# A change to a kernel

A Trainium2 kernel in raw Bass. Each change is traced through the code before it is run; then its result is given, and at the end why.

## The inputs

From the reference program:

~~~python
D_MODEL = 1024
BATCH = 1
SEQ = 512
DEPTH = 2
CHUNK = 64
Q_BLOCK = 128
A_WIDTH = D_MODEL // 2
CONV_WIDTH = 31
B_WIDTH = D_MODEL // 2
LRU_BLOCKS = 8
LRU_BLOCK_DIM = B_WIDTH // LRU_BLOCKS
LRU_CONV_WIDTH = 4
LRU_C = 8.0
IN_WIDTH = 2 * A_WIDTH + 2 * B_WIDTH
DIFF_HEADS = D_MODEL // 128
DIFF_HEAD_DIM = 64
DIFF_V_DIM = 2 * DIFF_HEAD_DIM
QK_WIDTH = DIFF_HEADS * 2 * DIFF_HEAD_DIM
V_WIDTH = DIFF_HEADS * DIFF_V_DIM
ROPE_THETA = 10000.0
D_FF = ((8 * D_MODEL // 3 + 255) // 256) * 256
LN_EPS = 1e-5
DN_ALPHA = (2 * DEPTH) ** 0.25
DN_BETA = (8 * DEPTH) ** -0.25
N_EVEN = (DEPTH + 1) // 2
N_ODD = DEPTH // 2
NEG_INF = -1e30
HEAD_DIM = 64
H_SB = 4
H_FOX = 4
H_MLA = 4
H_DIL = 4
N_HEADS_OUT = H_SB + H_FOX + H_MLA + H_DIL
D_MIX = N_HEADS_OUT * HEAD_DIM
MLA_Q_LORA = 256
MLA_KV_LORA = 128
MLA_NOPE = 64
MLA_ROPE = 32
MLA_V = HEAD_DIM
DIL_BRANCHES = ((128, 1), (512, 4), (2048, 16))
N_BR = len(DIL_BRANCHES)
N_SB = 3 * H_SB * HEAD_DIM
N_GROUPS = 4
TOP_K = 2
def setup_inputs(seed=0):
    out = dict(first_inputs(seed))
    for name, value in second_inputs(seed + 1).items():
        if name != "x":
            out[name + "_2"] = value
    return out
def setup_inputs(seed=0):
    import zlib
    import numpy as np
    out = dict(_drawn_inputs(seed))
    spreads = {}
    factors = {'even_b_in': 3.58,
     'even_conv_b': 4.077,
     'even_cnorm_g': 5.371,
     'even_cnorm_b': 6.999,
     'even_lru_conv_b': 3.647,
     'even_b_a': 42.303,
     'even_b_x': 33.098,
     'odd_subln_g': 5.683,
     'b_forget_2': 8.0,
     'g_cq_2': 8.0,
     'g_ckv_2': 5.064,
     'g_head_2': 3.994,
     'b_group_2': 23.966,
     'b_expert_2': 8.0}
    for name, (base, spread) in spreads.items():
        noise = np.random.default_rng([zlib.crc32(name.encode()), seed]).standard_normal(out[name].shape)
        drawn = base * np.exp(spread * noise) if base else spread * noise
        out[name] = __import__('jax').numpy.asarray(drawn.astype(out[name].dtype))
    for name, factor in factors.items():
        out[name] = (out[name] * factor).astype(out[name].dtype)
    return out
~~~

## The kernel

This version passes the check below. Parts that the changes do not touch are left out, as marked.

~~~python
from contextlib import ExitStack, contextmanager
import numpy as np
# ... lines 3 to 8 stand in the diff
AX = mybir.AxisListType
P = 128
T = 512
D = 1024
DT = D // P
QB = T // P
DEPTH = 2
FF = 2816
FT = FF // P
AT = 4
CONV = 31
LCONV = 4
HEADS1 = 8
ALPHA = (2 * DEPTH) ** 0.25
# ... lines 23 to 26 left out
EXPERTS = 16
# ... lines 28 to 34 stand in the diff
DIL_K, SB_K, FOX_K = 12, 18, 20
DIL_V, SB_V, FOX_V = 22, 28, 30
CKV, MISC = 32, 33
W_IN2_GROUPS = 9
MLA_Q, MLA_KV, FOX_C = 0, 12, 22
HID, GATE = 0, 4
ROPE0, ROPE1 = 64, 96
M_BAND, M_TRI, M_MOD4, M_MOD16, M_CHUNK, M_STRICT, M_KEEP = 0, 128, 256, 768, 1280, 1408, 1536
M_COLS = 1664
C_ID, C_ONE, C_HALF, C_ROT, C_ROTM = 0, 128, 256, 384, 512
# ... lines 45 to 51 left out
def columns(table):
    at, out = 0, {}
# ... lines 54 to 59 left out
class Counts:
    def __init__(self, eng):
        self.eng, self.n, self.turns = eng, {}, []
    def of(self, event, scale=1, more=0):
        total = self.n.get(event, 0) * scale + more
        for reg, per in self.turns:
            if per.get(event):
                total = reg * (per[event] * scale) + total
        return total
    def add(self, event, k=1):
        self.n[event] = self.n.get(event, 0) + k
    @contextmanager
    def loop(self, turns, per):
        before = dict(self.n)
        with self.eng.Fori(0, turns) as i:
            self.turns.append((i, per))
            yield i
            self.turns.pop()
        for event in self.n:
            assert self.n[event] - before.get(event, 0) in (0, per.get(event, 0)), (event, self.n, before, per)
        self.n = {e: before.get(e, 0) + turns * per.get(e, 0) for e in {**self.n, **per}}
def steps_of(kind):
    plan = []
    for qb in range(QB):
        if kind == "dil":
            lo = max(qb - 1, 0)
# ... lines 86 to 90 left out
        else:
            rows = {"sb": 64, "fox": 66, "mla": 96}[kind]
# ... lines 93 to 99 left out
def t_turns(kind):
    values = 3 if kind == "dil" else 1
    return 2 * (values + sum(-(-len(blocks_of(kind, s)) // 4) for s in steps_of(kind)))
PAIR = {"steps": 2 * QB}
STAGED = {"dil": 9, "diff": 3, "sb": 3, "fox": 7, "mla": 4}
def build(nc, a, out):
    es = ExitStack()
    with es:
        def sb(name, *shape, dt=F32):
            return es.enter_context(nc.sbuf_tensor("sb_" + name, list(shape), dt))
# ... lines 110 to 132 stand in the diff
        rec = shared[:, :, :].rearrange("p a t -> p (a t)")[:, 0:AT * 520].rearrange("p (j t) -> p j t", t=520)
# ... lines 134 to 137 left out
        ps = es.enter_context(nc.psum_tensor("ps", [P, 8, T], F32))
# ... lines 139 to 144 stand in the diff
        layer_in = sem("layer_in")
        gates_in = sem("gates_in")
        sg_ready = sem("sg_ready")
        norm_sum = sem("norm_sum")
        norm_dev = sem("norm_dev")
        norm_sq = sem("norm_sq")
        norm_var = sem("norm_var")
        norm_inv = sem("norm_inv")
        norm_rstd = sem("norm_rstd")
        norm_out = sem("norm_out")
        rot_full = [sem(f"rot_full{b}") for b in range(2)]
        rot_free = [sem(f"rot_free{b}") for b in range(2)]
        staged = [sem(f"staged{b}") for b in range(2)]
        scored = sem("scored")
        kept = sem("kept")
        max_ready = sem("max_ready")
        exp_done = sem("exp_done")
        p_ready = sem("p_ready")
        o_full = sem("o_full")
        o_free = sem("o_free")
        t_full = sem("t_full")
        t_free = sem("t_free")
        fox_rows = sem("fox_rows")
        kept_gate = sem("kept_gate")
        route_in = sem("route_in")
        route_exp = sem("route_exp")
        spread_in = sem("spread_in")
        spread_full = [sem(f"spread_full{b}") for b in range(2)]
        spread_free = [sem(f"spread_free{b}") for b in range(2)]
        out_done = sem("out_done")
        ENGINES = 3
        def settle(e):
            e.sem_inc(settled, 1)
        def phase_wait(e, c):
# ... lines 179 to 184 stand in the diff
            phase_wait(e, c)
# ... lines 186 to 213 stand in the diff
                    m = e.matmul(ps[:, 4, :], avg, data(j), start=j == 0, stop=j == n - 1)
# ... lines 215 to 225 left out
        def norm_dve(e, c, data, n, width, eps, centred=False, each=False, scaled=None):
# ... lines 227 to 232 left out
            for g in range(n if each else 1):
# ... lines 234 to 243 left out
                for j in [g] if each else range(n):
                    if scaled:
                        e.scalar_tensor_tensor(data(j), data(j), scaled(j), row, ALU.mult, ALU.mult)
                    else:
                        e.tensor_tensor(data(j), data(j), row, ALU.mult).then_inc(norm_out, 1)
        def norm_act(e, c, data, n, centred=False, each=False, final=None):
# ... lines 250 to 264 left out
        def x_tile(j):
            return x[:, j, :]
        def o_tile(j):
            return o[:, j, :]
        def affine(params, gain, shift):
            def final(e, j, src):
                e.activation(x[:, j, :], src(j), ACT.Identity, bias=params[:, shift + j:shift + j + 1],
                             scale=params[:, gain + j:gain + j + 1])
# ... lines 273 to 443 left out
        def attend_dve(e, c, kind, pairs, o_first):
# ... lines 445 to 450 left out
            with c.loop(pairs, per_turn(kind)) as i:
                for what, t in order(kind):
# ... lines 453 to 471 left out
                    elif what == "head":
# ... lines 473 to 479 left out
                        for s, seg in enumerate(segs):
                            col = 4 + s if kind == "dil" else s
# ... lines 482 to 518 left out
        def route_dve(e, c):
# ... lines 520 to 554 left out
            e.tensor_tensor(route[:, :, RW:RW + 1], route[:, :, RMAX + 1:RMAX + 2], route[:, :, RMAX:RMAX + 1],
                            ALU.subtract).then_inc(route_in, 1)
# ... lines 557 to 600 left out
        def spread_pe(e, c):
            for k in range(EXPERTS):
                e.wait_ge(spread_in, c.of("spread", 2, k + 1))
                e.wait_ge(spread_free[k % 2], c.of("spread", 1, k // 2 + 1))
# ... lines 605 to 609 left out
        def spread_act(e, c):
            for k in range(EXPERTS):
                e.wait_ge(spread_full[k % 2], c.of("spread", 1, k // 2 + 1))
                e.copy(big[:, GATE + k, :], ps[:, 1 + k % 2, :]).then_inc(spread_free[k % 2], 1)
            c.add("spread", EXPERTS // 2)
        block = es.enter_context(nc.Block())
# ... lines 616 to 622 stand in the diff
        def _(e):
            c = Counts(e)
            def load(dst, src, s):
# ... lines 626 to 632 stand in the diff
            load(masks[:, :], a["masks"], const_in)
# ... lines 634 to 646 left out
            with c.loop(LAYERS2, LAYER) as l:
# ... lines 648 to 660 left out
                e.wait_ge(fox_rows, c.of("fox", 8 * 16, 8 * 16))
# ... lines 662 to 668 left out
                load_tiles(e, c, 2, lambda i, b: a["w_out2"][l, i * RING + b], DT * P)
# ... lines 670 to 682 stand in the diff
            phase_wait(e, c)
            load(out, x[:, :, :], out_done)
            e.wait_ge(out_done, 16)
        @block.tensor
# ... lines 687 to 706 stand in the diff
                for g in range(2):
                    m = e.matmul(ps[:, 4 * g + j, :], gates_w[:, AT * g + j, :], big[:, 12 + j, :], start=True, stop=True)
                m.then_inc(sg_ready, 1)
# ... lines 710 to 720 stand in the diff
            attend_pe(e, c, "diff", HEADS1 // 2)
# ... lines 722 to 728 stand in the diff
            with c.loop(LAYERS2, LAYER) as l:
# ... lines 730 to 736 stand in the diff
# ... lines 737 to 739 left out
# ... lines 740 to 747 stand in the diff
# ... lines 748 to 751 left out
# ... lines 752 to 783 stand in the diff
                ln(o_tile)
        @block.scalar
        def _(e):
            c = Counts(e)
            e.sem_inc(exp_done, SETS)
            def ln(data, params, gain, shift):
                f = affine(params, gain, shift)
                norm_act(e, c, data, DT, centred=True, final=lambda e, j: f(e, j, data))
# ... lines 792 to 810 stand in the diff
            e.activation(small[:, 8:12], p1[:, COL1["lam"]:COL1["lam"] + AT], ACT.Abs)
            e.drain()
# ... lines 813 to 825 stand in the diff
            for j in range(AT):
# ... lines 827 to 835 left out
            norm_act(e, c, lambda j: big[:, 8 + j, :], AT, centred=True,
# ... lines 837 to 848 stand in the diff
            attend_act(e, c, "diff", HEADS1 // 2)
# ... lines 850 to 871 stand in the diff
# ... lines 872 to 881 left out
                e.activation(g, g, ACT.Ln, bias=1.0).then_inc(kept_gate, 1)
# ... lines 883 to 886 left out
# ... lines 887 to 892 stand in the diff
                attend_act(e, c, "fox", 2)
                attend_act(e, c, "sb", 2)
# ... lines 895 to 915 stand in the diff
        def _(e):
            c = Counts(e)
            def ln(data):
                norm_dve(e, c, data, DT, D, LN_EPS, centred=True)
# ... lines 920 to 950 stand in the diff
            def taps(src, width, weights, bias, dst):
                for j in range(AT):
                    e.tensor_scalar(dst(j), src(j, 0), col(weights, j), col(bias, j), ALU.mult, ALU.add)
                for k in range(1, width):
                    e.drain()
                    for j in range(AT):
                        e.scalar_tensor_tensor(dst(j), src(j, k), col(weights, AT * k + j), dst(j), ALU.mult, ALU.add)
# ... lines 958 to 972 stand in the diff
# ... lines 973 to 1000 left out
            for j in range(AT):
                e.tensor_tensor_scan(root[:, j, :], h[:, j, :], gi[:, j, :], 0.0, ALU.mult, ALU.add)
# ... lines 1003 to 1013 stand in the diff
            attend_dve(e, c, "diff", HEADS1 // 2, 0)
# ... lines 1015 to 1035 stand in the diff
                phase(e, c)
# ... lines 1037 to 1043 left out
                e.wait_ge(kept_gate, c.of("fox", 1, 1))
# ... lines 1045 to 1049 left out
                e.memset(big[64:65, FOX_C, :], 1.0)
# ... lines 1051 to 1059 stand in the diff
                rope_dve(e, c, 2, cosm, sinm, lambda i, b: i * 2 + (MLA_Q + b))
# ... lines 1061 to 1065 left out
                phase(e, c)
# ... lines 1067 to 1093 stand in the diff
    r = np.zeros((P, P), np.float32)
    for start, width in rows:
        half = width // 2
# ... lines 1097 to 1100 left out
def constants():
# ... lines 1102 to 1127 left out
    tabs[ROPE0:ROPE1, 2, :], tabs[ROPE0:ROPE1, 3, :] = np.tile(cos, (2, 1)), np.tile(sin, (2, 1))
    return masks, consts, tabs
def by_tile(w, cols=P):
    *lead, k, n = w.shape
    m = len(lead)
# ... lines 1133 to 1138 stand in the diff
    return np.ascontiguousarray(np.concatenate(parts, axis=1))
def lay_out(i):
# ... lines 1141 to 1144 left out
    b_in = g["even_b_in"][0].reshape(16, P)[order].reshape(-1)
    gates = np.zeros((P, 2 * AT, P), np.float32)
# ... lines 1147 to 1158 left out
    at = {"sb": 0, "fox": 768, "f": 1536, "cq": 1540, "ckv": 1796, "kr": 1924, "dil": 1956}
# ... lines 1160 to 1176 left out
    return {
# ... lines 1178 to 1184 stand in the diff
    }
# ... lines 1186 to 1196 left out
~~~

## The check

Each version is built for the chip and then run in the instruction-level simulator with its race detector on. The run must end, and the outputs must be finite and agree with the reference within bounds. A version can fail by a data race, a semaphore race, a deadlock, NaN or inf, wrong values, a read of memory that it has not written, or a refusal by the build. The simulator fills memory that was never written with NaN and refuses most reads of bytes that still belong to an earlier tile. The race detector takes semaphore waits and drains, with what follows from them, as order. Queue order serves between TensorE's matmuls and transposes, except in the row-tile case below; on another engine it does not order a compute instruction's write after an earlier compute instruction's read, whatever the distance. It also counts as data races, when nothing orders them, two engines on one PSUM bank and 32-partition quadrant, reads included; two matmuls from different row tiles of one tiling mode into one bank and quadrant; and two Pool instructions in which different Q7 cores both read or both write the same 16 partitions, the cores being counted from each operand's start partition. A wait on an engine's compute instruction covers its earlier compute instructions. Most reads of SBUF or PSUM bytes last written under another tensor's name are refused, padding included.

## Change 1, to the kernel above

~~~diff
--- before.py
+++ after.py
@@ -3,6 +3,7 @@
 import concourse.bass as bass
 from concourse import mybir
 F32 = mybir.dt.float32
+F32R = mybir.dt.float32r
 U32 = mybir.dt.uint32
 ALU = mybir.AluOpType
 ACT = mybir.ActivationFunctionType
@@ -28,7 +29,7 @@
 GROUPS = 4
 ET = 4
 RING = 4
-SLOT = FT * P
+SLOT = FT * P // 2
 BIG = 34
 LAYERS2 = 2
 DIL_Q, SB_Q, FOX_Q, CQ = 0, 6, 8, 10
@@ -110,23 +111,39 @@
         def sem(name):
             return es.enter_context(nc.semaphore(name))
         x = sb("x", P, DT, T)
-        o = sb("o", P, DT, T)
-        big = sb("big", P, BIG, T)
-        shared = sb("shared", P, 10, T)
         ring = sb("ring", P, RING, SLOT)
+        w_hi = sb("w_hi", P, 2, SLOT, dt=F32R)
+        w_lo = sb("w_lo", P, 2, SLOT, dt=F32R)
         tabs = sb("tabs", P, 4, T)
         masks = sb("masks", P, M_COLS)
         consts = sb("consts", P, C_COLS)
         p1 = sb("p1", P, NP1)
         p2 = sb("p2", P, NP2)
-        probs = sb("probs", P, 2, 1280)
-        probs_t = sb("probs_t", P, 10, P)
-        scan = sb("scan", P, T)
-        vtok = sb("vtok", P, 1024)
         stat = sb("stat", P, 2, 16)
         small = sb("small", P, 40)
         route = sb("route", P, QB, 96)
         picks = sb("picks", P, QB, 8, dt=U32)
+        arena = es.enter_context(nc.sbuf_tensor("arena", [P, 2560 + 1280 + 512 + 1024 + (BIG + 10 + DT) * T], F32))
+        base = nc.sbuf_base - 4 * arena.shape[1]
+        def at(name, offset, *shape, dt=F32):
+            return nc.alloc_sbuf_tensor_at("at_" + name, list(shape), dt, offset=base + 4 * offset)
+        probs = at("probs", 0, P, 2, 1280)
+        probs_t = at("probs_t", 2560, P, 10, P)
+        scan = at("scan", 3840, P, T)
+        vtok = at("vtok", 4352, P, 1024)
+        big_at = 5376
+        big = at("big", big_at, P, BIG, T)
+        shared_at = big_at + BIG * T
+        shared = at("shared", shared_at, P, 10, T)
+        o_at = shared_at + 10 * T
+        o = at("o", o_at, P, DT, T)
+        h_hi = at("h_hi", 0, P, FT, T, dt=F32R)
+        h_lo = at("h_lo", FT * T, P, FT, T, dt=F32R)
+        h_raw = shared[:, 0:2, :]
+        high = (at("high_hi", shared_at + 2 * T, P, DT, T, dt=F32R), at("high_lo", o_at, P, DT, T, dt=F32R))
+        low = (at("low_hi", big_at + 16 * T, P, DT, T, dt=F32R), at("low_lo", big_at + 24 * T, P, DT, T, dt=F32R))
+        eh_hi = at("eh_hi", shared_at + 2 * T, P, ET, T, dt=F32R)
+        eh_lo = at("eh_lo", shared_at + 6 * T, P, ET, T, dt=F32R)
         sq = shared
         st_q, st_k, st_v = shared[:, 0:3, :], shared[:, 3:6, :], shared[:, 6:9, :]
         u_buf = o[:, :, :].rearrange("p a t -> p (a t)")[:, 0:AT * 544].rearrange("p (j t) -> p j t", t=544)
@@ -139,6 +156,11 @@
         w_full = [sem(f"w_full{b}") for b in range(RING)]
         tile_done = [sem(f"tile_done{b}") for b in range(RING)]
         bank_free = [sem(f"bank_free{b}") for b in range(RING)]
+        hi_done = [sem(f"hi_done{b}") for b in range(RING)]
+        slot_split = [sem(f"slot_split{b}") for b in range(RING)]
+        act_hi = sem("act_hi")
+        act_split = sem("act_split")
+        hid_done = sem("hid_done")
         phase_done = sem("phase_done")
         const_in = sem("const_in")
         settled = sem("settled")
@@ -179,6 +201,7 @@
             e.wait_ge(phase_done, c.of("phase", ENGINES))
             settle(e)
         def phase(e, c):
+            settle(e)
             e.drain()
             e.sem_inc(phase_done, 1)
             c.add("phase")
@@ -186,28 +209,118 @@
         def load_tiles(e, c, groups, srcs, width):
             with c.loop(groups, {"group": 1}) as i:
                 for b in range(RING):
-                    e.wait_ge(tile_done[b], c.of("group", 1, 1))
+                    e.wait_ge(slot_split[b], c.of("group", 1, 1))
                     src = srcs(i, b)
                     e.dma_start(ring[:, b, 0:width], src).then_inc(w_full[b], 16)
                 c.add("group")
-        def mul_tiles(e, c, groups, kt, rhs, rows=P):
+        def split_act(e, c, width, b, ahead):
+            e.wait_ge(w_full[b], c.of("group", 16, 16 + 16 * ahead))
+            e.activation(w_hi[:, b % 2, 0:width], ring[:, b, 0:width], ACT.Copy).then_inc(hi_done[b], 1)
+        def split_dve(e, c, width, b, ahead):
+            e.wait_ge(hi_done[b], c.of("group", 1, 1 + ahead))
+            e.tensor_tensor(w_lo[:, b % 2, 0:width], ring[:, b, 0:width], w_hi[:, b % 2, 0:width].bitcast(F32),
+                            ALU.subtract).then_inc(slot_split[b], 1)
+        def take_tiles(e, c, groups, split, width, take, start=True, end=True, loop=True):
+            def group(i, last):
+                for b in range(RING):
+                    e.wait_ge(tile_done[b], c.of("group", 1, 2))
+                    m = take(i, b)
+                    if m is not None:
+                        m.then_inc(bank_free[b], 1)
+                    if b < 2 or not last:
+                        split(e, c, width, (b + 2) % RING, b // 2)
+                c.add("group")
+            if start:
+                for b in range(2):
+                    split(e, c, width, b, 0)
+            turns = groups - 1 if end else groups
+            if turns > 1 and loop:
+                with c.loop(turns, {"group": 1}) as i:
+                    group(i, False)
+            else:
+                for i in range(turns):
+                    group(i, False)
+            if end:
+                group(groups - 1, True)
+        def hidden_tiles(e, c, split, take):
+            for b in range(2):
+                split(e, c, DT * P, b, 0)
+            def group(i, last):
+                for b in range(RING):
+                    e.wait_ge(tile_done[b], c.of("group", 1, 2))
+                    m = take(i, b)
+                    if m is not None:
+                        m.then_inc(bank_free[b], 1)
+                    if b < 2 or not last:
+                        split(e, c, DT * P, (b + 2) % RING, b // 2)
+                c.add("group")
+            with c.loop(FT // 2 - 1, {"group": 1, "hidden": 2}) as i:
+                group(i, False)
+            group(FT // 2 - 1, True)
+        def expert_tiles(e, c, split, take):
+            def group(k, g, last):
+                width = DT * P if g < 2 else ET * P
+                ahead = DT * P if g in (0, 3) else ET * P
+                for b in range(RING):
+                    e.wait_ge(tile_done[b], c.of("group", 1, 2))
+                    m = take(k, g, b)
+                    if m is not None:
+                        m.then_inc(bank_free[b], 1)
+                    if b < 2:
+                        split(e, c, width, b + 2, 0)
+                    elif not last:
+                        split(e, c, ahead, b - 2, 1)
+                c.add("group")
+            for b in range(2):
+                split(e, c, DT * P, b, 0)
+            with c.loop(EXPERTS - 1, {"group": 4, "hidden": ET}) as k:
+                for g in range(4):
+                    group(k, g, False)
+            for g in range(4):
+                group(EXPERTS - 1, g, g == 3)
+        def mul3(e, out_, k, cols, b, rhs_hi, rhs_lo, start, stop):
+            hi, lo = w_hi[:, b % 2, k * cols:(k + 1) * cols], w_lo[:, b % 2, k * cols:(k + 1) * cols]
+            e.matmul(out_, hi, rhs_hi, start=start, stop=False)
+            e.matmul(out_, hi, rhs_lo, start=False, stop=False)
+            return e.matmul(out_, lo, rhs_hi, start=False, stop=stop)
+        def mul_tiles(e, c, groups, halves):
             with c.loop(groups, {"group": 1}) as i:
                 for b in range(RING):
-                    e.wait_ge(w_full[b], c.of("group", 16, 16))
+                    e.wait_ge(slot_split[b], c.of("group", 1, 2))
                     e.wait_ge(bank_free[b], c.of("group", 1, 1))
-                    for k in range(kt):
-                        m = e.matmul(ps[0:rows, b, :], ring[:, b, k * rows:(k + 1) * rows], rhs(k),
-                                     start=k == 0, stop=k == kt - 1)
+                    for k in range(DT):
+                        m = mul3(e, ps[:, b, :], k, P, b, halves[0][:, k, :], halves[1][:, k, :], k == 0, k == DT - 1)
                     m.then_inc(tile_done[b], 1)
                 c.add("group")
-        def take_tiles(e, c, groups, take):
-            with c.loop(groups, {"group": 1}) as i:
-                for b in range(RING):
-                    e.wait_ge(tile_done[b], c.of("group", 1, 2))
-                    take(i, b).then_inc(bank_free[b], 1)
-                c.add("group")
-        def skip_tiles(c, groups):
-            c.add("group", groups)
+        def halve_act(e, c, halves, src):
+            for j in range(DT):
+                e.activation(halves[0][:, j, :], src(j), ACT.Copy).then_inc(act_hi, 1)
+        def halve_dve(e, c, halves, src):
+            for j in range(DT):
+                e.wait_ge(act_hi, c.of("halves", 1, j + 1))
+                e.tensor_tensor(halves[1][:, j, :], src(j), halves[0][:, j, :].bitcast(F32), ALU.subtract)\
+                    .then_inc(act_split, 1)
+            c.add("halves", DT)
+        def halve_pe(e, c):
+            e.wait_ge(act_split, c.of("halves", 1, DT))
+            settle(e)
+            c.add("halves", DT)
+        def silu_act(e, c, b, j):
+            e.wait_ge(hid_done, c.of("hidden", 1, 1))
+            c.add("hidden")
+            return e.activation(h_raw[:, j % 2, :], ps[:, b, :], ACT.Silu)
+        def hidden_dve(e, c, b, j, hi, lo, gate=None):
+            e.wait_ge(bank_free[b - 1], c.of("group", 1, 2))
+            c.add("hidden")
+            h = h_raw[:, j % 2, :]
+            e.tensor_tensor(h, h, ps[:, b, :], ALU.mult).then_inc(bank_free[b], 1)
+            e.drain()
+            if gate is not None:
+                e.tensor_tensor(h, h, gate, ALU.mult)
+                e.drain()
+            e.tensor_copy(hi, h)
+            e.drain()
+            e.tensor_tensor(lo, h, hi.bitcast(F32), ALU.subtract).then_inc(hid_done, 1)
         def norm_pe(e, c, data, n, avg, centred=False, each=False):
             if centred:
                 for j in range(n):
@@ -616,7 +729,7 @@
         LAYER = {"group": W_IN2_GROUPS + 2 + 2 + 4 * EXPERTS, "phase": 14, "layer": 1, "rope": 6 + 3, "steps": 2 * 8 * 4,
                  "routes": 1, "spread": EXPERTS // 2, "norm_sum": 2, "norm_dev": 2 * DT, "norm_out": 2 * DT,
                  "norm_sq": 3 * DT + 3, "norm_inv": 4 + DT, "norm_var": 4 + DT, "norm_rstd": 4 + DT, "fox": 1,
-                 "kept": 16, "turns": 2 * sum(t_turns(k) for k in ("dil", "mla", "fox", "sb")),
+                 "halves": 3 * DT, "hidden": EXPERTS * ET, "kept": 16, "turns": 2 * sum(t_turns(k) for k in ("dil", "mla", "fox", "sb")),
                  "st0": 2 * sum(STAGED[k] for k in ("dil", "mla", "fox", "sb")),
                  "st1": 2 * sum(STAGED[k] for k in ("dil", "mla", "fox", "sb"))}
         @block.sync
@@ -626,7 +739,7 @@
                 e.dma_start(dst, src).then_inc(s, 16)
             def feed_forward(layer):
                 load_tiles(e, c, FT // 2, lambda i, b: a["w_up" if b % 2 else "w_gate"][layer, i * 2 + b // 2], DT * P)
-                load_tiles(e, c, 2, lambda i, b: a["w_down"][layer, i * RING + b], FT * P)
+                load_tiles(e, c, 4, lambda i, b: a["w_down"][layer, i * RING + b], SLOT)
             load(x[:, :, :], a["x"], const_in)
             load(p1[:, :], a["p1"], const_in)
             load(consts[:, :], a["consts"], const_in)
@@ -670,13 +783,13 @@
                 with c.loop(EXPERTS, {"group": 4}) as k:
                     for half in range(2):
                         for b in range(RING):
-                            e.wait_ge(tile_done[b], c.of("group", 1, 1))
+                            e.wait_ge(slot_split[b], c.of("group", 1, 1))
                             e.dma_start(ring[:, b, 0:DT * P], a["w3" if b % 2 else "w1"][l, k, 2 * half + b // 2])\
                                 .then_inc(w_full[b], 16)
                         c.add("group")
                     for half in range(2):
                         for b in range(RING):
-                            e.wait_ge(tile_done[b], c.of("group", 1, 1))
+                            e.wait_ge(slot_split[b], c.of("group", 1, 1))
                             e.dma_start(ring[:, b, 0:ET * P], a["w2"][l, k, RING * half + b]).then_inc(w_full[b], 16)
                         c.add("group")
                 c.add("phase", 8)
@@ -687,20 +800,34 @@
         def _(e):
             c = Counts(e)
             e.sem_inc(scored, LEAD)
-            for s in (*tile_done, *bank_free, *rot_free, *spread_free, t_free, o_free):
+            for s in (*tile_done, *slot_split, *bank_free, *rot_free, *spread_free, t_free, o_free):
                 e.sem_inc(s, 1)
+            e.sem_inc(hid_done, 2)
             e.sem_inc(o_full, SETS)
             def ln(data):
                 norm_pe(e, c, data, DT, ones, centred=True)
                 phase(e, c)
             def feed_forward():
-                mul_tiles(e, c, FT // 2, DT, x_tile)
-                phase(e, c)
-                mul_tiles(e, c, 2, FT, lambda k: big[:, k, :])
+                halve_pe(e, c)
+                mul_tiles(e, c, FT // 2, high)
+                c.add("hidden", FT)
+                phase(e, c)
+                with c.loop(4, {"group": 1}) as i:
+                    for b in range(RING):
+                        e.wait_ge(slot_split[b], c.of("group", 1, 2))
+                        if b % 2 == 0:
+                            e.wait_ge(bank_free[b + 1], c.of("group", 1, 1))
+                        for k in range(FT // 2):
+                            kt = b % 2 * (FT // 2) + k
+                            m = mul3(e, ps[:, b - b % 2, :], k, P, b, h_hi[:, kt, :], h_lo[:, kt, :],
+                                     kt == 0, kt == FT - 1)
+                        m.then_inc(tile_done[b], 1)
+                    c.add("group")
                 phase(e, c)
                 ln(x_tile)
             e.wait_ge(const_in, 6 * 16)
-            mul_tiles(e, c, 4, DT, x_tile)
+            halve_pe(e, c)
+            mul_tiles(e, c, 4, low)
             phase(e, c)
             phase(e, c)
             for j in range(AT):
@@ -710,11 +837,13 @@
             phase(e, c)
             norm_pe(e, c, lambda j: big[:, 8 + j, :], AT, ones, centred=True)
             phase(e, c)
-            mul_tiles(e, c, 2, DT, lambda k: big[:, 8 + k, :])
+            halve_pe(e, c)
+            mul_tiles(e, c, 2, low)
             phase(e, c)
             ln(x_tile)
             feed_forward()
-            mul_tiles(e, c, 6, DT, x_tile)
+            halve_pe(e, c)
+            mul_tiles(e, c, 6, high)
             phase(e, c)
             rope_pe(e, c, HEADS1, consts[:, C_ROT:C_ROT + P], lambda i, b: i * 2 + b)
             phase(e, c)
@@ -722,7 +851,8 @@
             phase(e, c)
             norm_pe(e, c, o_tile, HEADS1, ones, each=True)
             phase(e, c)
-            mul_tiles(e, c, 2, DT, o_tile)
+            halve_pe(e, c)
+            mul_tiles(e, c, 2, low)
             phase(e, c)
             ln(x_tile)
             feed_forward()
@@ -730,7 +860,8 @@
                 e.wait_ge(layer_in, c.of("layer", 16, 16))
                 settle(e)
                 c.add("layer")
-                mul_tiles(e, c, W_IN2_GROUPS, DT, x_tile)
+                halve_pe(e, c)
+                mul_tiles(e, c, W_IN2_GROUPS, high)
                 phase(e, c)
                 for first in (DIL_Q, DIL_K):
                     rope_pe(e, c, 3, consts[:, C_ROT:C_ROT + P], lambda i, b: i * 2 + (first + b))
@@ -740,8 +871,15 @@
                 norm_pe(e, c, lambda j: big[:, CQ + j, :], 2, ones)
                 norm_pe(e, c, lambda j: big[:, CKV + j, :], 1, ones)
                 phase(e, c)
-                mul_tiles(e, c, 1, 2, lambda k: big[:, CQ + k, :], rows=ROPE1)
-                mul_tiles(e, c, 1, 1, lambda k: big[:, CKV + k, :])
+                for kt, first, rows in ((2, CQ, ROPE1), (1, CKV, P)):
+                    for b in range(RING):
+                        e.wait_ge(w_full[b], c.of("group", 16, 16))
+                        e.wait_ge(bank_free[b], c.of("group", 1, 1))
+                        for k in range(kt):
+                            m = e.matmul(ps[0:rows, b, :], ring[:, b, k * rows:(k + 1) * rows], big[:, first + k, :],
+                                         start=k == 0, stop=k == kt - 1)
+                        m.then_inc(tile_done[b], 1)
+                    c.add("group")
                 phase(e, c)
                 rope_pe(e, c, 2, consts[:, C_ROTM:C_ROTM + P], lambda i, b: i * 2 + (MLA_Q + b))
                 rope_pe(e, c, 1, consts[:, C_ROTM:C_ROTM + P], lambda i, b: MISC if b == 0 else MLA_Q + 4)
@@ -752,32 +890,34 @@
                 phase(e, c)
                 norm_pe(e, c, o_tile, DT, half1, each=True)
                 phase(e, c)
-                mul_tiles(e, c, 2, DT, o_tile)
+                halve_pe(e, c)
+                mul_tiles(e, c, 2, low)
                 phase(e, c)
                 ln(x_tile)
                 route_pe(e)
                 phase(e, c)
                 spread_pe(e, c)
                 phase(e, c)
-                with c.loop(EXPERTS, {"group": 4}) as k:
+                halve_pe(e, c)
+                with c.loop(EXPERTS, {"group": 4, "hidden": ET}) as k:
                     for half in range(2):
                         for b in range(RING):
-                            e.wait_ge(w_full[b], c.of("group", 16, 16))
+                            e.wait_ge(slot_split[b], c.of("group", 1, 2))
                             e.wait_ge(bank_free[b], c.of("group", 1, 1))
                             for kt in range(DT):
-                                m = e.matmul(ps[:, b, :], ring[:, b, kt * P:(kt + 1) * P], x[:, kt, :],
-                                             start=kt == 0, stop=kt == DT - 1)
+                                m = mul3(e, ps[:, b, :], kt, P, b, low[0][:, kt, :], low[1][:, kt, :],
+                                         kt == 0, kt == DT - 1)
                             m.then_inc(tile_done[b], 1)
                         c.add("group")
-                    for b in (1, 3):
-                        e.wait_ge(bank_free[b], c.of("group", 1, 1))
+                    e.wait_ge(hid_done, c.of("hidden", 1, 2 + ET))
+                    c.add("hidden", ET)
                     for half in range(2):
                         for b in range(RING):
-                            e.wait_ge(w_full[b], c.of("group", 16, 16))
+                            e.wait_ge(slot_split[b], c.of("group", 1, 2))
                             e.wait_ge(bank_free[b], c.of("group", 1, 1))
                             for kt in range(ET):
-                                m = e.matmul(ps[:, b, :], ring[:, b, kt * P:(kt + 1) * P], big[:, HID + kt, :],
-                                             start=kt == 0, stop=kt == ET - 1)
+                                m = mul3(e, ps[:, b, :], kt, P, b, eh_hi[:, kt, :], eh_lo[:, kt, :],
+                                         kt == 0, kt == ET - 1)
                             m.then_inc(tile_done[b], 1)
                         c.add("group")
                 phase(e, c)
@@ -792,19 +932,28 @@
                 phase(e, c)
             def col(name, j=0):
                 return p1[:, COL1[name] + j:COL1[name] + j + 1]
-            def take(turns, dst, scale=1.0, banks=(0, 2), func=ACT.Copy):
-                with c.loop(turns, {"group": 1}) as i:
-                    for b in banks:
-                        e.wait_ge(tile_done[b], c.of("group", 1, 2))
-                        e.activation(dst(i, b), ps[:, b, :], func, scale=scale).then_inc(bank_free[b], 1)
-                    c.add("group")
+            def copies(dst, scale=1.0):
+                def take(i, b):
+                    if b % 2 == 0:
+                        return e.activation(dst(i, b), ps[:, b, :], ACT.Copy, scale=scale)
+                return take
+            def nothing(i, b):
+                return None
             def take_one(b, dst, scale=1.0):
                 e.wait_ge(tile_done[b], c.of("group", 1, 2))
                 e.activation(dst, ps[0:dst.shape[0], b, :], ACT.Copy, scale=scale).then_inc(bank_free[b], 1)
+            def out_product(src):
+                halve_act(e, c, low, src)
+                take_tiles(e, c, 2, split_act, DT * P, nothing)
+                phase(e, c)
             def feed_forward(layer):
-                take(FT // 2, lambda i, b: big[:, i * 2 + b // 2, :], func=ACT.Silu)
-                phase(e, c)
-                c.add("group", 2)
+                halve_act(e, c, high, x_tile)
+                def take(i, b):
+                    if b % 2 == 0:
+                        return silu_act(e, c, b, b // 2)
+                hidden_tiles(e, c, split_act, take)
+                phase(e, c)
+                take_tiles(e, c, 4, split_act, SLOT, nothing)
                 phase(e, c)
                 ln(x_tile, p1, COL1[f"fg{layer}"], COL1[f"fb{layer}"])
             e.wait_ge(const_in, 6 * 16)
@@ -813,13 +962,13 @@
             e.activation(small[:, 12:16], small[:, 8:12], ACT.Exp, scale=-1.0)
             e.drain()
             e.activation(small[:, 16:20], small[:, 12:16], ACT.Ln, bias=1.0)
-            for j in range(AT):
-                e.wait_ge(tile_done[0], c.of("group", 1, 2))
-                e.activation(big[:, j, :], ps[:, 0, :], ACT.Sigmoid, bias=col("b_in", 4 * j)).then_inc(bank_free[0], 1)
-                e.wait_ge(tile_done[2], c.of("group", 1, 2))
-                e.activation(big[:, 4 + j, :], ps[:, 2, :], ACT.Gelu_apprx_tanh, bias=col("b_in", 4 * j + 2))\
-                    .then_inc(bank_free[2], 1)
-                c.add("group")
+            halve_act(e, c, low, x_tile)
+            def gates(j, b):
+                if b == 0:
+                    return e.activation(big[:, j, :], ps[:, 0, :], ACT.Sigmoid, bias=col("b_in", 4 * j))
+                if b == 2:
+                    return e.activation(big[:, 4 + j, :], ps[:, 2, :], ACT.Gelu_apprx_tanh, bias=col("b_in", 4 * j + 2))
+            take_tiles(e, c, 4, split_act, DT * P, gates, loop=False)
             phase(e, c)
             phase(e, c)
             e.activation(small[:, 20:22], small[:, 2:4], ACT.Exp)
@@ -837,12 +986,12 @@
                      final=lambda e, j: e.activation(big[:, 8 + j, :], big[:, 8 + j, :], ACT.Silu, bias=col("cn_b", j),
                                                      scale=col("cn_g", j)))
             phase(e, c)
-            c.add("group", 2)
-            phase(e, c)
+            out_product(lambda j: big[:, 8 + j, :])
             ln(x_tile, p1, COL1["mg0"], COL1["mb0"])
             feed_forward(0)
-            take(2, lambda i, b: big[:, i * RING + b, :], 0.125)
-            take(4, lambda i, b: big[:, i * RING + (8 + b), :])
+            halve_act(e, c, high, x_tile)
+            take_tiles(e, c, 2, split_act, DT * P, copies(lambda i, b: big[:, i * RING + b, :], 0.125), end=False)
+            take_tiles(e, c, 4, split_act, DT * P, copies(lambda i, b: big[:, i * RING + (8 + b), :]), start=False)
             phase(e, c)
             c.add("rope", HEADS1)
             phase(e, c)
@@ -850,22 +999,22 @@
             phase(e, c)
             norm_act(e, c, o_tile, HEADS1, each=True)
             phase(e, c)
-            c.add("group", 2)
-            phase(e, c)
+            out_product(o_tile)
             ln(x_tile, p1, COL1["mg1"], COL1["mb1"])
             feed_forward(1)
             with c.loop(LAYERS2, LAYER) as l:
                 e.wait_ge(layer_in, c.of("layer", 16, 16))
                 settle(e)
                 c.add("layer")
-                take(2, lambda i, b: big[:, i * RING + b, :], 0.125)
-                take_one(0, big[:, FOX_Q, :], 0.125)
-                take_one(2, big[:, CQ, :])
-                c.add("group")
-                take(5, lambda i, b: big[:, i * RING + (DIL_K + b), :])
-                take_one(0, big[:, CKV, :])
-                take_one(2, o[:, 0, :])
-                c.add("group")
+                halve_act(e, c, high, x_tile)
+                w = DT * P
+                take_tiles(e, c, 2, split_act, w, copies(lambda i, b: big[:, i * RING + b, :], 0.125), end=False)
+                take_tiles(e, c, 1, split_act, w, lambda i, b: copies(
+                    lambda i, b: big[:, FOX_Q + b, :], 1.0 if b == 2 else 0.125)(i, b), start=False, end=False)
+                take_tiles(e, c, 5, split_act, w, copies(lambda i, b: big[:, i * RING + (DIL_K + b), :]),
+                           start=False, end=False)
+                take_tiles(e, c, 1, split_act, w, copies(lambda i, b: big[:, CKV, :] if b == 0 else probs[:, 0, 0:T]),
+                           start=False)
                 phase(e, c)
                 phase(e, c)
                 attend_act(e, c, "dil", 2)
@@ -887,6 +1036,8 @@
                 for b in (0, 2):
                     take_one(b, big[:, MLA_KV + b, :])
                 c.add("group")
+                for b in range(RING):
+                    e.sem_inc(hi_done[b], 2)
                 phase(e, c)
                 phase(e, c)
                 attend_act(e, c, "mla", 2)
@@ -895,21 +1046,17 @@
                 phase(e, c)
                 norm_act(e, c, o_tile, DT, each=True)
                 phase(e, c)
-                c.add("group", 2)
-                phase(e, c)
+                out_product(o_tile)
                 ln(x_tile, p2, COL2["ln1_g"], COL2["ln1_b"])
                 phase(e, c)
                 route_act(e, c)
                 spread_act(e, c)
                 phase(e, c)
-                with c.loop(EXPERTS, {"group": 4}) as k:
-                    for half in range(2):
-                        for b in (0, 2):
-                            e.wait_ge(tile_done[b], c.of("group", 1, 2))
-                            e.activation(big[:, HID + 2 * half + b // 2, :], ps[:, b, :], ACT.Silu)\
-                                .then_inc(bank_free[b], 1)
-                        c.add("group")
-                    c.add("group", 2)
+                halve_act(e, c, low, x_tile)
+                def take(k, g, b):
+                    if g < 2 and b % 2 == 0:
+                        return silu_act(e, c, b, b // 2)
+                expert_tiles(e, c, split_act, take)
                 phase(e, c)
                 ln(o_tile, p2, COL2["ln2_g"], COL2["ln2_b"])
         @block.vector
@@ -920,31 +1067,34 @@
                 phase(e, c)
             def col(name, j=0):
                 return p1[:, COL1[name] + j:COL1[name] + j + 1]
-            def add_to_x():
-                with c.loop(2, {"group": 1}) as i:
-                    for b in range(RING):
-                        e.wait_ge(tile_done[b], c.of("group", 1, 2))
-                        e.scalar_tensor_tensor(x[:, i * RING + b, :], x[:, i * RING + b, :], ALPHA, ps[:, b, :],
-                                               ALU.mult, ALU.add).then_inc(bank_free[b], 1)
-                    c.add("group")
+            def out_product(src):
+                def take(i, b):
+                    xt = x[:, i * RING + b, :]
+                    return e.scalar_tensor_tensor(xt, xt, ALPHA, ps[:, b, :], ALU.mult, ALU.add)
+                halve_dve(e, c, low, src)
+                take_tiles(e, c, 2, split_dve, DT * P, take)
                 phase(e, c)
             def feed_forward():
-                with c.loop(FT // 2, {"group": 1}) as i:
-                    for b in (1, 3):
-                        e.wait_ge(tile_done[b], c.of("group", 1, 2))
-                        e.wait_ge(bank_free[b - 1], c.of("group", 1, 2))
-                        h = big[:, i * 2 + b // 2, :]
-                        e.tensor_tensor(h, h, ps[:, b, :], ALU.mult).then_inc(bank_free[b], 1)
-                    c.add("group")
-                phase(e, c)
-                add_to_x()
+                def hidden(i, b):
+                    if b % 2:
+                        j = i * 2 + b // 2
+                        hidden_dve(e, c, b, b // 2, h_hi[:, j, :], h_lo[:, j, :])
+                def take(i, b):
+                    if b % 2:
+                        xt = x[:, i * 2 + b // 2, :]
+                        e.sem_inc(bank_free[b - 1], 1)
+                        return e.scalar_tensor_tensor(xt, xt, ALPHA, ps[:, b - 1, :], ALU.mult, ALU.add)
+                halve_dve(e, c, high, x_tile)
+                hidden_tiles(e, c, split_dve, hidden)
+                phase(e, c)
+                take_tiles(e, c, 4, split_dve, SLOT, take)
+                phase(e, c)
                 ln(x_tile)
-            def take(turns, dst, scale=1.0):
-                with c.loop(turns, {"group": 1}) as i:
-                    for b in (1, 3):
-                        e.wait_ge(tile_done[b], c.of("group", 1, 2))
-                        e.tensor_scalar(dst(i, b), ps[:, b, :], scale, None, ALU.mult).then_inc(bank_free[b], 1)
-                    c.add("group")
+            def copies(dst, scale=1.0):
+                def take(i, b):
+                    if b % 2:
+                        return e.tensor_scalar(dst(i, b), ps[:, b, :], scale, None, ALU.mult)
+                return take
             def take_one(b, dst, scale=1.0):
                 e.wait_ge(tile_done[b], c.of("group", 1, 2))
                 e.tensor_scalar(dst, ps[:, b, :], scale, None, ALU.mult).then_inc(bank_free[b], 1)
@@ -958,15 +1108,16 @@
             e.wait_ge(const_in, 6 * 16)
             e.memset(u_buf[:, :, 0:CONV - 1], 0.0)
             e.memset(rec[:, :, 0:LCONV - 1], 0.0)
-            for j in range(AT):
-                e.wait_ge(tile_done[1], c.of("group", 1, 2))
-                e.wait_ge(bank_free[0], c.of("group", 1, 2))
-                e.scalar_tensor_tensor(u_buf[:, j, CONV - 1:CONV - 1 + T], ps[:, 1, :], col("b_in", 4 * j + 1),
-                                       big[:, j, :], ALU.add, ALU.mult).then_inc(bank_free[1], 1)
-                e.wait_ge(tile_done[3], c.of("group", 1, 2))
-                e.tensor_scalar(rec[:, j, LCONV - 1:LCONV - 1 + T], ps[:, 3, :], col("b_in", 4 * j + 3), None, ALU.add)\
-                    .then_inc(bank_free[3], 1)
-                c.add("group")
+            halve_dve(e, c, low, x_tile)
+            def mixer_in(j, b):
+                if b == 1:
+                    e.wait_ge(bank_free[0], c.of("group", 1, 2))
+                    return e.scalar_tensor_tensor(u_buf[:, j, CONV - 1:CONV - 1 + T], ps[:, 1, :],
+                                                  col("b_in", 4 * j + 1), big[:, j, :], ALU.add, ALU.mult)
+                if b == 3:
+                    return e.tensor_scalar(rec[:, j, LCONV - 1:LCONV - 1 + T], ps[:, 3, :], col("b_in", 4 * j + 3),
+                                           None, ALU.add)
+            take_tiles(e, c, 4, split_dve, DT * P, mixer_in, loop=False)
             phase(e, c)
             taps(lambda j, k: rec[:, j, k:k + T], LCONV, "lconv_w", "lconv_b", lambda j: big[:, 12 + j, :])
             e.tensor_scalar(small[:, 24:28], p1[:, COL1["lam"]:COL1["lam"] + AT], -1.0, 0.0, ALU.mult, ALU.max)
@@ -1003,11 +1154,12 @@
             e.drain()
             e.tensor_tensor(big[:, 12:16, :], root, big[:, 4:8, :], ALU.mult)
             phase(e, c)
-            add_to_x()
+            out_product(lambda j: big[:, 8 + j, :])
             ln(x_tile)
             feed_forward()
-            take(2, lambda i, b: big[:, i * RING + b, :], 0.125)
-            take(4, lambda i, b: big[:, i * RING + (8 + b), :])
+            halve_dve(e, c, high, x_tile)
+            take_tiles(e, c, 2, split_dve, DT * P, copies(lambda i, b: big[:, i * RING + b, :], 0.125), end=False)
+            take_tiles(e, c, 4, split_dve, DT * P, copies(lambda i, b: big[:, i * RING + (8 + b), :]), start=False)
             phase(e, c)
             rope_dve(e, c, HEADS1, tabs[:, 0, :], tabs[:, 1, :], lambda i, b: i * 2 + b)
             phase(e, c)
@@ -1015,21 +1167,22 @@
             phase(e, c)
             norm_dve(e, c, o_tile, HEADS1, P, LN_EPS, each=True, scaled=lambda j: small[:, 5:6])
             phase(e, c)
-            add_to_x()
+            out_product(o_tile)
             ln(x_tile)
             feed_forward()
             with c.loop(LAYERS2, LAYER) as l:
                 e.wait_ge(layer_in, c.of("layer", 16, 16))
                 settle(e)
                 c.add("layer")
-                take(2, lambda i, b: big[:, i * RING + b, :], 0.125)
-                take_one(1, big[:, FOX_Q + 1, :], 0.125)
-                take_one(3, big[:, CQ + 1, :])
-                c.add("group")
-                take(5, lambda i, b: big[:, i * RING + (DIL_K + b), :])
-                take_one(1, big[:, MISC, :])
-                take_one(3, o[:, 1, :])
-                c.add("group")
+                halve_dve(e, c, high, x_tile)
+                w = DT * P
+                take_tiles(e, c, 2, split_dve, w, copies(lambda i, b: big[:, i * RING + b, :], 0.125), end=False)
+                take_tiles(e, c, 1, split_dve, w, lambda i, b: copies(
+                    lambda i, b: big[:, FOX_Q + b, :], 1.0 if b == 3 else 0.125)(i, b), start=False, end=False)
+                take_tiles(e, c, 5, split_dve, w, copies(lambda i, b: big[:, i * RING + (DIL_K + b), :]),
+                           start=False, end=False)
+                take_tiles(e, c, 1, split_dve, w, copies(lambda i, b: big[:, MISC, :] if b == 1 else probs[:, 1, 0:T]),
+                           start=False)
                 phase(e, c)
                 for first in (DIL_Q, DIL_K):
                     rope_dve(e, c, 3, tabs[:, 0, :], tabs[:, 1, :], lambda i, b: i * 2 + (first + b))
@@ -1051,9 +1204,16 @@
                 e.drain()
                 e.tensor_scalar(g[:, T:2 * T], f[:, T:2 * T], -1.0, None, ALU.mult)
                 phase(e, c)
+                for b in range(RING):
+                    e.wait_ge(tile_done[b], c.of("group", 1, 2))
+                    e.sem_inc(slot_split[b], 1)
                 c.add("group")
-                for b in (1, 3):
-                    take_one(b, big[:, MLA_KV + b, :])
+                for b in range(RING):
+                    if b % 2:
+                        take_one(b, big[:, MLA_KV + b, :])
+                    else:
+                        e.wait_ge(tile_done[b], c.of("group", 1, 2))
+                    e.sem_inc(slot_split[b], 1)
                 c.add("group")
                 phase(e, c)
                 cosm, sinm = tabs[:, 2, :], tabs[:, 3, :]
@@ -1067,27 +1227,20 @@
                 norm_dve(e, c, o_tile, DT, 64, RMS_EPS, each=True,
                          scaled=lambda j: p2[:, COL2["g_head"] + j:COL2["g_head"] + j + 1])
                 phase(e, c)
-                add_to_x()
+                out_product(o_tile)
                 ln(x_tile)
                 phase(e, c)
                 route_dve(e, c)
                 phase(e, c)
-                with c.loop(EXPERTS, {"group": 4}) as k:
-                    for half in range(2):
-                        for b in (1, 3):
-                            e.wait_ge(tile_done[b], c.of("group", 1, 2))
-                            e.wait_ge(bank_free[b - 1], c.of("group", 1, 2))
-                            h = big[:, HID + 2 * half + b // 2, :]
-                            e.tensor_tensor(h, h, big[:, k + GATE, :], ALU.mult)
-                            e.drain()
-                            e.tensor_tensor(h, h, ps[:, b, :], ALU.mult).then_inc(bank_free[b], 1)
-                        c.add("group")
-                    for half in range(2):
-                        for b in range(RING):
-                            e.wait_ge(tile_done[b], c.of("group", 1, 2))
-                            y = o[:, RING * half + b, :]
-                            e.tensor_tensor(y, y, ps[:, b, :], ALU.add).then_inc(bank_free[b], 1)
-                        c.add("group")
+                halve_dve(e, c, low, x_tile)
+                def take(k, g, b):
+                    if g >= 2:
+                        y = o[:, RING * (g - 2) + b, :]
+                        return e.tensor_tensor(y, y, ps[:, b, :], ALU.add)
+                    if b % 2:
+                        j = 2 * g + b // 2
+                        hidden_dve(e, c, b, b // 2, eh_hi[:, j, :], eh_lo[:, j, :], big[:, k + GATE, :])
+                expert_tiles(e, c, split_dve, take)
                 phase(e, c)
                 ln(o_tile)
 def rotation(rows):
@@ -1133,6 +1286,10 @@
     w = w.reshape(*lead, k // P, P, n // cols, cols)
     w = np.transpose(w, (*range(m), m + 2, m + 1, m, m + 3))
     return np.ascontiguousarray(w).reshape(*lead, n // cols, P, (k // P) * cols)
+def by_half(w):
+    *lead, tiles, p, n = w.shape
+    w = np.moveaxis(w.reshape(*lead, tiles, p, 2, n // 2), -2, -3)
+    return np.ascontiguousarray(w).reshape(*lead, 2 * tiles, p, n // 2)
 def by_column(v):
     return v.reshape(-1, P).T
 def pack(parts):
@@ -1178,7 +1335,7 @@
         "x": np.ascontiguousarray(g["x"][0].T.reshape(DT, P, T).transpose(1, 0, 2)),
         "p1": p1, "p2": p2, "consts": consts, "masks": masks, "tabs": tabs, "gates": gates,
         "w_in": np.ascontiguousarray(w_in), "w_out": by_tile(g["even_w_out"][0]),
-        "w_gate": by_tile(g["ffn_w_gate"]), "w_up": by_tile(g["ffn_w_up"]), "w_down": by_tile(g["ffn_w_down"]),
+        "w_gate": by_tile(g["ffn_w_gate"]), "w_up": by_tile(g["ffn_w_up"]), "w_down": by_half(by_tile(g["ffn_w_down"])),
         "w_qkv": by_tile(g["odd_w_qkv"][0]), "w_out1": by_tile(g["odd_w_out"][0]),
         "w_in2": by_tile(w_in2), "w_uq": by_tile(g["w_uq_2"], ROPE1), "w_ukv": by_tile(g["w_ukv_2"]),
         "w_out2": by_tile(g["w_out_2"]), "w1": by_tile(g["w1_2"]), "w3": by_tile(g["w3_2"]), "w2": by_tile(g["w2_2"]),
~~~

### Trace

1. Hunks in order.
- Constants: `F32R` added; `SLOT` halved to 1408. `HID, GATE = 0, 4` keeps its line.
- Buffers: `w_hi`, `w_lo` added. An `arena` carries probs, probs_t, scan, vtok, big, shared and o, plus overlapping names h_hi/h_lo, high, low and eh.
- Semaphores: hi_done, slot_split, act_hi, act_split, hid_done; `settle` added in `phase`.
- Helpers: split_act/split_dve, take_tiles, hidden_tiles, expert_tiles, mul3, halve_*, silu_act, hidden_dve.
- `LAYER` gains halves and hidden; loads wait slot_split; w_down comes in half tiles.
- Tensor, scalar and vector bodies: every big product becomes three F32R products; the w_uq/w_ukv groups stay plain.
- Host: `by_half` for w_down.

2. Space. The old ring was 4*2816 = 11264 floats. The new ring is 5632, and w_hi and w_lo are 2816 each, again 11264. The arena is 5376 + 52*512 floats, exactly the former probs, probs_t, scan, vtok, big, shared and o. Growth is nil apart from alignment.

3. Arena map, in floats. probs 0, probs_t 2560, scan 3840, vtok 4352, big 5376 to 22784, shared 22784 to 27904, o 27904 to 32000. h_hi is 0 to 11264 and h_lo 11264 to 22528, both below shared. high_hi is shared rows 2 to 9 and high_lo is all of o. h_raw is shared rows 0 and 1. low_hi is big rows 16 to 23, low_lo big rows 24 to 31. eh_hi and eh_lo are shared rows 2 to 5 and 6 to 9. No name passes the end.

4. Split ring. First group: `split_act` for b=0 waits w_full[0] >= 16 and writes w_hi slot 0; `split_dve` waits hi_done[0] >= 1 and increments slot_split[0] from 1 to 2. PE waits `c.of("group", 1, 2)` = 2, then increments tile_done[0] to 2. Can slot 0 be overwritten for b=2 too soon? Both engines wait tile_done[0] >= 2 before splitting b=2, so PE has finished with both halves. The last group skips the splits for b>=2, and the next call starts with b=0,1. The DMA reload waits slot_split[b] one higher per group; its increment follows the DVE read, which followed hi_done, hence also the ACT read. This closes.

5. `take_tiles` joins. For 2 groups with end=False and then 4 with start=False: two loop turns, three loop turns and one last. Each non-last group's b=2,3 split the next group's 0,1 with ahead=1, so the waits are 32 and hi_done 2 at group 0. The chain 2, 1, 5, 1 in the layer gives 9 = W_IN2_GROUPS. Closed.

6. The plain groups. PE waits w_full rather than slot_split. ACT adds 2 to every hi_done, and DVE adds 1 to slot_split per bank per group after waiting tile_done. Thus each counter advances by two for two groups, and the reload waits until PE has read the ring. Agrees.

7. FFN hidden part. hid_done starts at 2. The nth silu (from 0) waits n+1, so n-1 products are done before h_raw[n%2] is rewritten, which covers product n-2. DVE waits bank_free[b-1] before reading h_raw. The drain between dependent DVE operations is present each time. Closed.

8. FFN down. PE accumulates kt 0 to 21 in bank b - b%2 over slots b and b+1: start at kt 0, stop at kt 21. DVE takes at odd b: `e.sem_inc(bank_free[b - 1], 1)` precedes the read of ps[:, b-1]. Does PE overwrite early? At even b PE waits bank_free[b+1], which the stt itself increments, so the early increment frees nothing here; a phase follows the last group. Closed.

9. Counts. FFN hidden adds 22 on every engine that uses it. Per layer: halves are w_in2, w_out2 and experts, 3*8 = 24; hidden is 16*4 = 64. The ACT and DVE phase counts move into `out_product` one for one. Agrees.

10. Names elsewhere. high over shared and o is written by ACT and DVE and then read by PE after act_split; o and shared are rewritten under their own names for attention and norms as far as printed. The two padding tiles that went to o[:, 0] and o[:, 1] now go to probs, since high_lo is in o. In the first mixer, gates take big rows 0 to 7 and low rows 16 to 31, disjoint. The left-out attention lines cannot be judged.

11. The expert block. Before it, `spread_act` runs `e.copy(big[:, GATE + k, :], ps[:, 1 + k % 2, :])` for k in 0..15, so with GATE = 4 the gates fill big rows 4 to 19. A phase follows, then `halve_act(e, c, low, x_tile)` writes low_hi, rows 16 to 23. Do they overlap? Rows 16, 17, 18 and 19, the gates of experts 12 to 15, are overwritten by the rounded x tiles 0 to 3. Does any printed line move GATE or read those gates earlier? The diff leaves `HID, GATE = 0, 4` as it was, and `big_at + 16 * T` fixes low.

12. Followed on. In `expert_tiles` DVE's take passes `big[:, k + GATE, :]` as gate. At k=0 row 4 is read, good; k=6 row 10, good; k=11 row 15, good; k=12 row 16, floats 5376+16*512 = 13568 onward, last written under the name low_hi. The read in `e.tensor_tensor(h, h, gate, ALU.mult)` is a read of bytes of another tensor. Ordering is not missing: DVE waited act_hi for all eight tiles in `halve_dve`, so this is not a race. Were the read let through, the gates would be activations of x and the values wrong.

13. Rest of the experts. DVE rewrites eh only after waiting tile_done of the previous expert's down tiles; PE waits hid_done >= 2 + ET per expert. The last split widths alternate 1024, 1024, 512, 512 with `ahead` 1024 for g in (0, 3), matching the loads. Nothing else found.

14. Weighing. The overlap in steps 11 and 12 occurs on every schedule, in the first turn of the second-model layers, at expert 12. The semaphores traced before it hold. The forecast is a refused read of bytes last written as low_hi, with wrong values only if that read were allowed.

Verdict before the run: it reads memory that it has not written, or goes out of bounds (chance of passing: 4 in 100).

### Result

The version read memory that it had not written, or went out of bounds.

~~~text
RuntimeError: Attempt to read data for sbuf tensor at_big_53 (id: 24) accessed memory that's potentially conflicting with
  - at_low_hi_60 (line 129, 
~~~

## Trying a fix

Steps 11 and 12 found this fault. `at_big_53` is the gate operand `big[:, k + GATE, :]`, and `at_low_hi_60` wrote rows 16 to 19 of it. Gates need 16 rows clear of `low`; the unused `HID` rows 0 to 3 supply them, so `GATE` becomes 0.

~~~diff
--- before.py
+++ after.py
@@ -39,5 +39,5 @@
 W_IN2_GROUPS = 9
 MLA_Q, MLA_KV, FOX_C = 0, 12, 22
-HID, GATE = 0, 4
+HID, GATE = 0, 0
 ROPE0, ROPE1 = 64, 96
 M_BAND, M_TRI, M_MOD4, M_MOD16, M_CHUNK, M_STRICT, M_KEEP = 0, 128, 256, 768, 1280, 1408, 1536
~~~

The gates now fill `big` rows 0 to 15, and `low_hi` begins at row 16, so every gate is still a `big` write when DVE reads it. Hidden tiles live in `eh_hi` and `eh_lo`, so rows 0 to 3 have no printed user there. No count or space changes. A left-out routing line might hold scratch in those rows, and the refused read may have hidden a later fault in the experts or the second layer. Chance of passing: 77 in 100.

The patched version passed the check.

The run confirms that gates in `big` rows 0 to 15 close the fault in the simulator; the patched version was not run on a chip. It cures the fault, adds no order and gives up nothing of the change. The former `HID` rows 0 to 3 supply only four of the sixteen rows; the other twelve are the old gate rows 4 to 15. The printed message names only the two tensors; that the read is the gate operand follows from the code, and the pass with only `GATE` changed bears it out. Moving `low` up inside `big` would not do: only rows 20 to 33 lie past the old gates, and `low` needs 16. That left-out lines keep nothing in rows 0 to 3 was a guess, which the pass supports.

## Why change 1 failed

Bytes hold the value written last, under whichever name, and the check refuses most reads under any other name; that rule is the check's. Before the change no split copy existed, PE read `x` directly, and nothing was laid over the gate rows. By the code a chip would be harmed (not run): the gates of experts 12 to 15 are gone, replaced by the high parts of x tiles 0 to 3.

The trace in hindsight. The forecast was right. Steps 11 and 12 decided it, and recounted, both hold, the float offset 5376 + 16*512 = 13568 included. Step 12's exclusion of a race also holds, since `halve_dve` waits act_hi for all eight tiles. Step 10 rested partly on left-out attention and norm lines, as it said. The patched version passes with only the value of `GATE` changed, which settles, for the simulator, the doubts over the split ring, the early `sem_inc(bank_free[b - 1], 1)`, the hidden counts and the padding moved to probs.

To carry over. When a change lays a new named buffer over rows of an older one, list the rows of every value still to be read there, the last loop index included, and compare them with the new buffer's first and last row.
